# A change to a kernel

A Trainium2 kernel in raw Bass. Each change is traced through the code before it is run; then its result is given, and at the end why.

## The inputs

From the reference program:

~~~python
D_MODEL = 1024
BATCH = 1
SEQ = 256
DEPTH = 2
ROPE_THETA = 10000.0
LN_EPS = 1e-5
RMS_EPS = 1e-6
DEEPNORM_ALPHA = (2 * DEPTH) ** 0.25
DEEPNORM_BETA = (8 * DEPTH) ** -0.25
NEG_BIG = -1e30
FORCE_SCORE = 1e4
HEAD_DIM = 64
SWA_Q_HEADS = 8
SWA_KV_HEADS = 2
SWA_WINDOW = 128
NSA_Q_HEADS = 8
NSA_KV_HEADS = 2
NSA_CMP_LEN = 32
NSA_CMP_STRIDE = 16
NSA_CMP_HIDDEN = 128
NSA_SEL_LEN = 64
NSA_N_SEL = 16
NSA_WINDOW = 512
NSA_QUERY_BLOCK = 64
BAND_QUERY_BLOCK = 128
MIX0_WIDTH = (SWA_Q_HEADS + NSA_Q_HEADS) * HEAD_DIM
MIX0_SPLITS = (
    SWA_Q_HEADS * HEAD_DIM,
    SWA_KV_HEADS * HEAD_DIM,
    SWA_KV_HEADS * HEAD_DIM,
    NSA_Q_HEADS * HEAD_DIM,
    NSA_KV_HEADS * HEAD_DIM,
    NSA_KV_HEADS * HEAD_DIM,
    NSA_KV_HEADS * HEAD_DIM,
    NSA_KV_HEADS * HEAD_DIM,
    NSA_KV_HEADS * HEAD_DIM,
    NSA_KV_HEADS * HEAD_DIM,
    3 * NSA_Q_HEADS,
)
MIX0_IN = sum(MIX0_SPLITS)
MLA_HEADS = 16
MLA_NOPE = 64
MLA_ROPE = 32
MLA_V = 64
MLA_Q_LORA = 384
~~~

The reference program's inputs, by name, type and shape:

~~~text
x: float32 [1, 256, 1024]
swa_nsa_w_in: float32 [1, 1024, 2072]
swa_sinks: float32 [1, 8]
nsa_cmp_pe_k: float32 [1, 32, 64]
nsa_cmp_k_w1: float32 [1, 2048, 128]
nsa_cmp_k_w2: float32 [1, 128, 64]
nsa_cmp_pe_v: float32 [1, 32, 64]
nsa_cmp_v_w1: float32 [1, 2048, 128]
nsa_cmp_v_w2: float32 [1, 128, 64]
swa_nsa_w_out: float32 [1, 1024, 1024]
mla_w_in: float32 [1, 1024, 672]
mla_q_norm: float32 [1, 384]
mla_kv_norm: float32 [1, 256]
mla_w_uq: float32 [1, 384, 1536]
mla_w_ukv: float32 [1, 256, 2048]
mla_w_out: float32 [1, 1024, 1024]
ln_mix_g: float32 [2, 1024]
ln_mix_b: float32 [2, 1024]
ln_ffn_g: float32 [2, 1024]
ln_ffn_b: float32 [2, 1024]
router_w: float32 [2, 1024, 64]
router_bias: float32 [2, 64]
expert_w_gate: float32 [2, 64, 1024, 256]
expert_w_up: float32 [2, 64, 1024, 256]
expert_w_down: float32 [2, 64, 256, 1024]
shared_w_gate: float32 [2, 1024, 256]
shared_w_up: float32 [2, 1024, 256]
shared_w_down: float32 [2, 256, 1024]
~~~

## The kernel

This version passes the check below. Parts that the changes do not touch are left out, as marked.

~~~python
from contextlib import ExitStack
import numpy as np
import concourse.bass as bass
from concourse import mybir
F32 = mybir.dt.float32
F32R = mybir.dt.float32r
U32 = mybir.dt.uint32
ALU = mybir.AluOpType
ACT = mybir.ActivationFunctionType
AX_X = mybir.AxisListType.X
P = 128
S, D = 256, 1024
TC = S // P
KC = D // P
HD, HALF = 64, 32
G, R = 2, 4
# ... lines 17 to 21 left out
CMP_LEN, CMP_STRIDE, CMP_HID = 32, 16, 128
NCMP = (S - CMP_LEN) // CMP_STRIDE + 1
WINDOW = 128
MH, NOPE, ROPE, MV = 16, 64, 32, 64
DQK = NOPE + ROPE
QL, KVL = 384, 256
IN1 = QL + KVL + ROPE
NE, NG, EPG, TOPG, TOPK, DE = 64, 8, 8, 4, 6, 256
ROUTED_SCALE = 2.5
LN_EPS, RMS_EPS = 1e-5, 1e-6
ALPHA = (2 * 2) ** 0.25
THETA = 10000.0
NEG = -1e30
# ... lines 35 to 41 stand in the diff
K_COS1, K_SIN1, K_CCOS, K_CSIN, K_CADD, K_CMUL = 896, 960, 1024, 1088, 1152, 1182
NCONST = 1212
# ... lines 44 to 50 stand in the diff
def mixture_constants():
    c = np.zeros((P, NMOEC), np.float32)
# ... lines 53 to 59 stand in the diff
    c = np.zeros((P, NCONST), np.float32)
    q = np.arange(P)[:, None]
    k = np.arange(P)[None, :]
# ... lines 63 to 66 left out
    def table(pos, d):
        inv = np.float32(THETA) ** (np.float32(-2.0) * np.arange(d // 2, dtype=np.float32) / np.float32(d))
        ang = pos.astype(np.float32)[:, None] * inv.astype(np.float32)[None, :]
        return np.tile(np.cos(ang), 2), np.tile(np.sin(ang), 2)
# ... lines 71 to 85 left out
BOTH = dict(
# ... lines 87 to 95 stand in the diff
    + list(BOTH) + [f"{n}{L}" for L in range(2) for n in EACH]
# ... lines 97 to 104 left out
def bass_hybrid_block(nc, x, w_in0, sinks, pe_k, ck1, ck2, pe_v, cv1, cv2, w_out0, w_in1, q_norm,
                      kv_norm, w_uq, w_ukv, w_out1, ln_mix_g, ln_mix_b, ln_ffn_g, ln_ffn_b,
                      router_w, router_bias, e_gate, e_up, e_down, s_gate, s_up, s_down, const, moe_const, out):
    ctx = ExitStack()
    with ctx:
        def sb(name, cols):
            return ctx.enter_context(nc.sbuf_tensor(name, [P, cols], F32))
        sem = {n: ctx.enter_context(nc.semaphore(n)) for n in SEMS}
        cst = sb("cst", NCONST)
        xn = sb("x_rows", TC * D)
        at_room = (nc.sbuf_base + 31) // 32 * 32
# ... lines 116 to 124 stand in the diff
        arena = sb("arena", 10800)
        tmp = sb("tmp", 1280)
        rw = sb("rw", KC * NE)
        rbias = sb("rbias", NE)
        small = sb("small", 256)
        PS = [ctx.enter_context(nc.psum_tensor(f"psum{i}", [P, 1024], F32)) for i in range(4)]
        BANK = [PS[i // 2][:, 512 * (i % 2):512 * (i % 2) + 512] for i in range(8)]
        def v(ap, **k):
            names = list(k)
            return ap.rearrange("p (" + " ".join(names) + ") -> p " + " ".join(names), **k)
        ident = cst[:, K_ID:K_ID + P]
        xrow = v(xn[:, :], t=TC, d=D)
        xcol = v(xt, c=KC, t=S)
        slot = [ring[:, i * SLOT:(i + 1) * SLOT] for i in range(NSLOT)]
        lng, lnb = lnp[:, 0:D], lnp[:, D:2 * D]
        wout = v(wbig, c=KC, d=D)
        def expert(w):
            gu = w[:, 0:2 * KC * DE].rearrange("p (m c f) -> p c m f", m=2, c=KC)
# ... lines 143 to 168 left out
        last = slot[3]
# ... lines 170 to 183 left out
        uq = v(slot[2][:, 0:QL // P * MH * DQK], c=QL // P, n=MH * DQK)
# ... lines 185 to 193 left out
        ct1 = v(ct1_flat, c=5, t=S)
        RMS_PARTS = ((0, QL), (QL, QL + KVL))
        pt1 = arena[:, e0 + 5 * S:e0 + 5 * S + 1024]
# ... lines 197 to 214 stand in the diff
        rsb = v(arena[:, M0 + 256:M0 + 384], t=TC, e=NE)
        top8 = arena[:, M0 + 384:M0 + 512].rearrange("p (t g k) -> p t g k", t=TC, g=NG)
# ... lines 217 to 221 left out
        esc = v(arena[:, M0 + 640:M0 + 784], t=TC, k=72)
        epick = v(arena[:, M0 + 784:M0 + 928], t=TC, k=72)
# ... lines 224 to 239 stand in the diff
            branch, qc, g = (0, n // 2, n % 2) if n < 4 else (1 + m // 2 % 2, m // 4, m % 2)
            qb, kb, vc = [(0, 4, C_VA), (5, 9, C_VS), (5, 10, C_VW)][branch]
            rows = slice(HD * g, HD * g + HD)
# ... lines 243 to 275 left out
        def expert_gate_up(sp, L, k, e):
            load_gate_up(sp, slot[k], one(e_gate, L, e), one(e_up, L, e), sem[f"gu{k}_in{L}"])
        def expert_down(sp, L, k, e):
            load_down(sp, slot[k], one(e_down, L, e), sem[f"dn{k}_in{L}"])
# ... lines 280 to 302 stand in the diff
            load_expert(sp, L, 3, 3)
            sp.dma_start(mcon, moe_const).then_inc(sem["moec_in"], 16)
            sp.wait_ge(sem["lnmix_dve"], TC * (L + 1))
# ... lines 306 to 320 stand in the diff
        @block.sync
        def _(sp):
            def rows(w, c):
                return w.rearrange("(p c) n -> p c n", c=c)
# ... lines 325 to 342 left out
            sp.wait_ge(sem["gates_pe"], 1)
# ... lines 344 to 357 stand in the diff
            sp.dma_start(wout, w_out1[0].rearrange("(c p) n -> p c n", p=P)).then_inc(sem["wout_in"], 16)
# ... lines 359 to 363 left out
            load_expert(sp, 1, 1, 1)
# ... lines 365 to 371 stand in the diff
                sp.dma_start(orows[:, tc, :], xrow[:, tc, :]).then_inc(sem["out_done"], 16)
            sp.wait_ge(sem["out_done"], 16 * TC)
        def pe_columns(pe, st, tc, wait=None, base=0):
# ... lines 375 to 380 left out
                    mm.then_inc(sem["xt_pe"], 1)
        def columns_ready(eng, st, tc):
            eng.wait_ge(sem["xt_act"], 3 * st + 2 + tc)
            if tc:
                eng.wait_ge(sem["xt_dve"], st + 1)
# ... lines 386 to 400 left out
        def pe_attention(pe, L):
            units = UNITS[L]
            n = len(units)
            for u in range(n + 3):
# ... lines 405 to 420 left out
                if u >= 3:
# ... lines 422 to 433 left out
                    else:
                        ob = v(BANK[6 + U["qc"]][:, U["g"] * 256:U["g"] * 256 + 256], j=2, q=P)
                        for odd in range(2):
                            for c in range(U["qc"] + 1):
                                first = c == 0 and U["branch"] == 0
                                last = c == U["qc"] and (U["branch"] == 0 or U["branch"] == 2 and U["g"] == G - 1)
# ... lines 440 to 454 left out
        OUT = (PS[0], PS[3])
        def pe_out_part(pe, L, tc, steps_):
            for i in steps_:
                half, c = i // KC, i % KC
# ... lines 459 to 461 left out
                    mm.then_inc(sem["out_pe"], 1)
# ... lines 463 to 475 left out
        def pe_shared(pe, L):
            gu = v(wbig[:, 0:2 * KC * DE], m=2, c=KC, f=DE)
# ... lines 478 to 483 left out
                mm.then_inc(sem["sgu_pe"], 1)
# ... lines 485 to 491 left out
            pe.matmul(BANK[2][:, 2 * NE:3 * NE], ones, sel[:, 1, :], start=False, stop=True).then_inc(sem["rank_pe"], 1)
            for tc in range(TC):
                pe.wait_ge(sem["sh_dve"], TC * L + tc + 1)
                if tc:
                    pe.wait_ge(sem["rank_dve"], L + 1)
                for c in range(2):
                    mm = pe.transpose(BANK[3 - tc][:, c * P:(c + 1) * P], shh[tc][:, c:c + 2 * P - 1:2], ident)
# ... lines 499 to 604 stand in the diff
        @block.tensor
        def _(pe):
# ... lines 607 to 700 left out
            for c in range(5):
                for tc in range(TC):
                    o = (c % 2) * S + tc * P
                    if c < 3:
                        src = c1[:, tc, c:c + 3 * P - 2:3]
                    else:
                        src = c1[:, tc, QL + c - 3:QL + c - 3 + 2 * P - 1:2]
# ... lines 708 to 716 left out
            pe.wait_ge(sem["wuq_in"], 16)
# ... lines 718 to 754 left out
        def act_columns(act, st, after=None):
            for b in range(3):
                tc, c = b // 2, b % 2 * 4
                act.wait_ge(sem["xt_pe"], 4 * st + b + 1)
                nc.scalar.copy(xcol[:, c:c + 4, tc * P:(tc + 1) * P], v(BANK[b], c=4, t=P)).then_inc(sem["xt_act"], 1)
                if after and b:
                    after(b - 1)
# ... lines 762 to 768 stand in the diff
            for u in range(n + 2):
                if L == 0 and u == 7:
                    act.wait_ge(sem["cpt_pe"], 1)
                    nc.scalar.copy(cpt, v(BANK[6], u=4, q=P)).then_inc(sem["cpt_act"], 1)
                if u < n:
                    U = units[u]
# ... lines 775 to 786 left out
                if u >= 2:
                    U = units[u - 2]
# ... lines 789 to 792 left out
                    nc.scalar.copy(PTBUF[L][:, 0:R * w], PS[2][:, 0:R * w]).then_inc(sem["ptr_act"], 1)
        def act_logits(act, L):
            act.wait_ge(sem["logit_pe"], L * BOTH["logit_pe"] + 1)
            nc.scalar.activation(rs, v(BANK[0][:, 0:TC * NE], t=TC, e=NE), ACT.Exp, scale=-1.0).then_inc(sem["sig_act"], 1)
        def act_moe(act, L):
# ... lines 798 to 842 stand in the diff
            for i, n in enumerate(PARTS0):
                act.wait_ge(sem["proj_pe0"], 2 * i + 1)
                nc.scalar.copy(qkv[:, 0, n * 512:(n + 1) * 512], BANK[2 * n]).then_inc(sem["proj_act0"], 1)
# ... lines 846 to 890 left out
            for u in range(16):
                act.wait_ge(sem["qk_pe"], BOTH["qk_pe"] + u + 1)
                h = 2 * (u % 8)
                if u < 8:
                    nc.scalar.copy(kt1[0:NOPE, h:h + 2, :], v(BANK[u % 4][0:NOPE, :], h=2, t=S)).then_inc(sem["qk_act"], 1)
                else:
                    nc.scalar.copy(qt1[0:DQK, h:h + 2, :], v(BANK[u % 4][0:DQK, :], h=2, t=S)).then_inc(sem["qk_act"], 1)
            act_attention(act, 1)
# ... lines 899 to 919 stand in the diff
            pool.memset(kcmpt, 0.0).then_inc(sem["power_pool"], 1)
            pool.wait_ge(sem["hid_pe"], 1)
            pool.memset(last[:, 0:512], 0.0).then_inc(sem["zero_pool"], 1)
            pool.memset(last[:, 768:768 + 512], 0.0).then_inc(sem["zero_pool"], 1)
            pool.wait_ge(sem["power_pool"], 1)
            def roots(a, b, n=1):
                for i in range(a, b):
# ... lines 927 to 937 stand in the diff
            chain = [0]
            def link(ins):
                chain[0] += 1
                ins.then_inc(sem["dve_chain"], 1)
                dve.wait_ge(sem["dve_chain"], chain[0])
            marks = {}
            def mark(ins, name):
                ins.then_inc(sem[name], 1)
                marks[name] = marks.get(name, 0) + 1
# ... lines 947 to 950 left out
                dve.wait_ge(sem["xt_pe"], 4 * st + 4)
                mark(V.tensor_copy(xcol[:, 4:8, P:2 * P], v(BANK[3], c=4, t=P)), "xt_dve")
            def bc(ap, shape):
                return ap.to_broadcast(shape)
            def apply_rope(src, dsts, cos, sin, heads, half, done=None):
# ... lines 956 to 966 left out
                for a, b, (o1, o2), view in dsts:
                    V.tensor_tensor(o1, view(t[:, a:b, 0:half]), view(u[:, a:b, half:d]), ALU.subtract)
                    ins = V.tensor_tensor(o2, view(t[:, a:b, half:d]), view(u[:, a:b, 0:half]), ALU.add)
# ... lines 970 to 975 left out
            def inverse_root(issue):
                roots[0] += 1
                mark(issue(), "var_dve")
                dve.wait_ge(sem["root_pool"], roots[0])
# ... lines 980 to 996 stand in the diff
                    roots[0] += 1
                    mark(V.tensor_scalar(var[:, 0:1], mv[:, 1:2], LN_EPS, None, ALU.add), "var_dve")
# ... lines 999 to 1001 left out
            def attention(L):
                units = UNITS[L]
                n = len(units)
                for u in range(n + 3):
                    if u < n:
                        U = units[u]
# ... lines 1008 to 1014 left out
                        ins = V.scalar_tensor_tensor(s, sc, U["scale"], mask[:, None, :].to_broadcast([P, R, w]),
# ... lines 1016 to 1020 left out
                        if U["sink"]:
                            link(ins)
                            sk = nsink[:, u % 2 * R:(u % 2 + 1) * R]
                            ins = V.tensor_tensor(m, m, sk, ALU.min)
# ... lines 1025 to 1045 left out
            def compressed_softmax():
                c8, cm = cs[:, :, :, 0:NCMP], v(crec, t=TC, h=8)
                dve.wait_ge(sem["cexp_act"], 1)
                for tc in range(TC):
                    mul = cst[:, K_CMUL + tc * NCMP:K_CMUL + (tc + 1) * NCMP]
                    ins = V.tensor_tensor(cp[:, tc, :, 0:NCMP], c8[:, tc], mul[:, None, :].to_broadcast([P, 8, NCMP]), ALU.mult)
# ... lines 1052 to 1058 left out
            def normalise(L, U, u):
# ... lines 1060 to 1069 left out
                s = v(SBUFS[L][u % 3][:, 0:R * w], j=R, k=w)
                mark(V.tensor_tensor(s, s, r4[:, :, None].to_broadcast([P, R, w]), ALU.mult), "norm_dve")
# ... lines 1072 to 1078 stand in the diff
                dve.wait_ge(sem["router_in"], L * BOTH["router_in"] + 32)
                link(V.tensor_scalar(rs, rs, 1.0, None, ALU.add))
# ... lines 1081 to 1103 left out
                for tc in range(TC):
                    e3 = v(esc[:, tc, 0:NE], g=NG, k=EPG)
                    ins = V.tensor_tensor(e3, e3, gneg[:, tc, :, None].to_broadcast([P, NG, EPG]), ALU.add)
# ... lines 1107 to 1122 left out
            def moe(L):
                for tc in range(TC):
                    dve.wait_ge(sem["ssilu_act"], TC * L + tc + 1)
                    mark(V.tensor_tensor(shh[tc], ssg[tc], BANK[tc][:, DE:2 * DE], ALU.mult), "sh_dve")
                dve.wait_ge(sem["rank_pe"], L + 1)
# ... lines 1128 to 1134 stand in the diff
                    if not isinstance(i, int) or i:
                        dve.wait_ge(sem[f"slots_pe{L}"], i)
                    iota = mcon[:, None, None, bass.ds(i * NSLOT // NE * CAP + M_IOTA, CAP)]
                    mine = rank[:, :, bass.ds(i * NSLOT % NE, NSLOT), None]
                    V.tensor_tensor(onehot, iota.to_broadcast([P, TC, NSLOT, CAP]), mine.to_broadcast([P, TC, NSLOT, CAP]),
# ... lines 1140 to 1211 stand in the diff
            hv = [v(h, k=2, n=32)[:, :, 0:G * NCMP] for h in hidw]
            def windows():
                dve.wait_ge(sem["kcv_act"], 2)
                dve.wait_ge(sem["pet_act"], 1)
                for i in range(2):
                    for lh in range(2):
                        for g in range(G):
                            src = kcv[0:HD, 2 * i + g, lh * 16:lh * 16 + NCMP * CMP_STRIDE]\
# ... lines 1220 to 1286 left out
            for tc in range(TC):
                add = cst[:, K_CADD + tc * NCMP:K_CADD + (tc + 1) * NCMP]
# ... lines 1289 to 1362 left out
~~~

## The check

Each version is built for the chip and then run in the instruction-level simulator with its race detector on. The run must end, and the outputs must be finite and agree with the reference within bounds. A version can fail by a data race, a semaphore race, a deadlock, NaN or inf, wrong values, a read of memory that it has not written, or a refusal by the build. The simulator fills memory that was never written with NaN and refuses most reads of bytes that still belong to an earlier tile.

## Change 1, to the kernel above

~~~diff
--- before.py
+++ after.py
@@ -35,7 +35,6 @@
 LOWEST, PICKED = -3e38, 3e38
 GELU_C = 2.0 * float(np.sqrt(2.0 / np.pi))
 NSLOT = 4
-SUMS = 3
 NPAIR = NSLOT // 2
 SLOT = 3 * D * DE // P
 K_ID, K_CAUSAL, K_SWA, K_COS, K_SIN = 0, 128, 384, 640, 768
@@ -44,7 +43,6 @@
 CAP = 64
 M_BEFORE, M_ONES, M_IOTA, M_TOK, M_PASS = 0, 128, 256, 576, 578
 NMOEC = 581
-NOWHERE = 4096.0
 GROUPS = NE // NSLOT
 NBLK = 4
 BC = KC // NBLK
@@ -53,7 +51,7 @@
     c[:, M_BEFORE:M_BEFORE + P] = np.arange(P)[:, None] < np.arange(P)[None, :]
     c[:, M_ONES:M_ONES + P] = 1.0
     c[:, M_IOTA:M_IOTA + 320] = np.arange(320)[None, :]
-    c[:, M_TOK:M_TOK + TC] = np.arange(P)[:, None] + P * np.arange(TC)[None, :] - NOWHERE
+    c[:, M_TOK:M_TOK + TC] = np.arange(P)[:, None] + P * np.arange(TC)[None, :] + 1
     c[:, M_PASS:M_PASS + 3] = CAP * np.arange(1, 4)[None, :]
     return c
 def constants():
@@ -87,9 +85,9 @@
     ln_mix_in=32, ln_ffn_in=32, wout_in=16, shared_in=48, router_in=32, moec_in=16, qk_pe=6, qk_act=6, score_pe=12,
     max_dve=24, exp_act=12, ptr_pe=12, ptr_act=12, pv_pe=12, o_dve=4, norm_dve=12, out_pe=2, lnmix_dve=2, lnffn_dve=2,
     logit_pe=1, sig_act=1, gate_dve=1, sgu_pe=2, ssilu_act=2, sh_dve=2, sht_pe=2, sht_act=2, sdown_pe=2,
-    rank_pe=1, rank_dve=1, table_dve=1, groups_dve=1, acc_dve=2, **{f"sum{tc}{j}_in": 16 for tc in range(TC) for j in range(SUMS)}, xt_pe=8, xt_act=6, xt_dve=2)
+    rank_pe=1, rank_dve=1, table_dve=1, groups_dve=1, acc_pe=2, xt_pe=8, xt_act=6, xt_dve=2)
 EACH = ["pick_dve", "slots_pe", "gates_dve", "gather_pe", "xhi_act", "xlo_dve", "xg_act", "xg_dve",
-        "gu_pe", "silu_act", "h_dve", "ht_pe", "ht_act", "down_pe", "ya_act", "yd_dve"] + [f"scatter{k}_out" for k in range(NPAIR)] + [f"{part}{k}_in" for part in ("gu", "dn") for k in range(NSLOT)]
+        "gu_pe", "silu_act", "h_dve", "spread_dve", "ht_pe", "ht_act", "down_pe", "ya_act", "yd_dve", "comb_pe"] + [f"{part}{k}_in" for part in ("gu", "dn") for k in range(NSLOT)]
 SEMS = (
     ["const_in", "x_in", "cmpw_in", "small1_in"]
     + [f"win_in{c}" for c in range(4)]
@@ -116,9 +114,9 @@
         room = sb("room", KC * S + 8 * D)
         xt, wbig = room[:, 0:KC * S], room[:, KC * S:KC * S + 8 * D]
         xhi = nc.alloc_sbuf_tensor_at("x_high", [P, TC * D], F32R, offset=at_room + 8192 + 16384)\
-            .rearrange("p (t d) -> p t d", t=TC)
+            .rearrange("p (t c q) -> p t c q", t=TC, c=KC)
         xlo = nc.alloc_sbuf_tensor_at("x_low", [P, TC * D], F32R, offset=at_room + 8192 + 16384 + 8192)\
-            .rearrange("p (t d) -> p t d", t=TC)
+            .rearrange("p (t c q) -> p t c q", t=TC, c=KC)
         ring = sb("ring", NSLOT * SLOT)
         lnp = sb("lnp", 2 * D)
         at_arena = (nc.sbuf_base + 31) // 32 * 32
@@ -197,18 +195,20 @@
         krt = arena[0:ROPE, e0 + 5 * S + 1024:e0 + 5 * S + 1024 + S]
         s1 = [xt[:, 0:1024], xt[:, 1024:2048], arena[:, e0:e0 + 1024]]
         attot = [xcol, v(slot[3][:, MH * S:MH * S + TC * D], c=KC, t=S)]
-        acc = v(arena[:, 0:TC * D], t=TC, d=D)
-        ys = [arena[:, 2048 + i * D:2048 + (i + 1) * D] for i in range(NPAIR)]
+        yhi = nc.alloc_sbuf_tensor_at("y_high", [P, D], F32R, offset=at_arena)[:, :]
+        ylo = nc.alloc_sbuf_tensor_at("y_low", [P, D], F32R, offset=at_arena + 4 * D)[:, :]
+        spread = nc.alloc_sbuf_tensor_at("spread", [P, NPAIR * S], F32R, offset=at_arena + 4 * 3584)\
+            .rearrange("p (j t) -> p j t", j=NPAIR)
         shh = [arena[:, 2048 + i * DE:2048 + (i + 1) * DE] for i in range(2)]
         ssg = [arena[:, 2560 + i * DE:2560 + (i + 1) * DE] for i in range(2)]
         sht = [v(arena[:, 3072 + i * 256:3328 + i * 256], c=2, t=P) for i in range(2)]
         shared_down = arena[:, 4096:4096 + DE // P * D]
-        hh = [arena[:, 6144 + i * DE:6144 + (i + 1) * DE] for i in range(NPAIR)]
-        ht = [v(arena[:, 6656 + i * 256:6656 + (i + 1) * 256], c=2, t=P) for i in range(NPAIR)]
+        hh = v(arena[:, 6144:6144 + DE], c=2, q=P)
+        ht = v(arena[:, 6656:6656 + 256], c=2, t=P)
         sg = arena[:, 7168:7168 + DE]
         onehot = nc.alloc_sbuf_tensor_at("onehot", [P, TC * NSLOT * CAP], F32R, offset=at_arena + 4 * 7424)\
             .rearrange("p (t e s) -> p t e s", t=TC, e=NSLOT)
-        xg = v(xt, c=KC, s=NSLOT * CAP)
+        xg = [v(buf, c=KC, s=NSLOT * CAP) for buf in (xt, wbig[:, 0:2048])]
         M0 = 8192
         gate = v(arena[:, M0:M0 + TC * NE], t=TC, e=NE)
         rs = v(arena[:, M0 + 128:M0 + 256], t=TC, e=NE)
@@ -224,16 +224,13 @@
         gsum = arena[:, M0 + 928:M0 + 930]
         most, over = arena[:, M0 + 930:M0 + 931], arena[:, M0 + 931:M0 + 934]
         sel = v(arena[:, M0 + 944:M0 + 1072], t=TC, e=NE)
-        pre = [v(arena[:, M0 + 128 + i * 128:M0 + 256 + i * 128], t=TC, e=NE) for i in range(2)]
         rank = v(arena[:, M0 + 1072:M0 + 1200], t=TC, e=NE)
-        table = v(arena[:, M0 + 1200:M0 + 1456], t=TC, e=NE, n=2)
+        table = nc.alloc_sbuf_tensor_at("table", [P, TC * NE * 3], F32R, offset=at_arena + 4 * (M0 + 1200))\
+            .rearrange("p (t e n) -> p t e n", t=TC, e=NE)
         gslot = v(arena[:, M0 + 1968:M0 + 1972], k=NPAIR, n=2)
         mcon = arena[:, M0 + 1984:M0 + 1984 + NMOEC]
-        rows_all = ctx.enter_context(nc.sbuf_tensor("rows", [P, NPAIR], U32))
-        rows_u = [rows_all[:, i:i + 1] for i in range(NPAIR)]
         more_groups = ctx.enter_context(nc.sbuf_tensor("more_groups", [P, 1], U32))
-        yd = [nc.dram_tensor(f"y_rows_dram{L}", [TOPK * S, D], F32).ap() for L in range(2)]
-        ysum = [v(slot[3], j=TOPK, d=D), v(wbig[:, 0:TOPK * D], j=TOPK, d=D)]
+        ACC = (PS[2], PS[3])
         PARTS0 = (2, 0, 1, 3)
         def unit0(n):
             m = n - 4
@@ -280,23 +277,19 @@
         def load_expert(sp, L, k, e):
             expert_gate_up(sp, L, k, e)
             expert_down(sp, L, k, e)
+        def pass_groups(eng):
+            more = eng.value_load(more_groups[0:1, 0:1], min_val=0, max_val=3 * GROUPS // 2)
+            return more * 2 + GROUPS, more + (GROUPS // 2 - 1)
         def refills(sp, L):
-            n_groups = sp.value_load(more_groups[0:1, 0:1], min_val=0, max_val=3 * GROUPS) + GROUPS
-            def group(i, first):
+            n_groups = pass_groups(sp)[0]
+            with sp.Fori(0, n_groups - 1) as i:
                 for j in range(NPAIR):
                     sp.wait_ge(sem[f"gu_pe{L}"], (i * NPAIR + j + 1) * 2)
                     for k in (2 * j, 2 * j + 1):
                         expert_gate_up(sp, L, k, ((i + 1) * NSLOT + k) % NE)
-                    if not first or j:
-                        sp.wait_ge(sem[f"down_pe{L}"], (i * NPAIR + j) * 2)
-                        for k in (2 * (1 - j), 2 * (1 - j) + 1):
-                            expert_down(sp, L, k, ((i + j) * NSLOT + k) % NE)
-            group(0, True)
-            with sp.Fori(1, n_groups - 1) as i:
-                group(i, False)
-            sp.wait_ge(sem[f"down_pe{L}"], (n_groups - 1) * NPAIR * 2)
-            for k in (NSLOT - 2, NSLOT - 1):
-                expert_down(sp, L, k, NE - NSLOT + k)
+                    sp.wait_ge(sem[f"down_pe{L}"], (i * NPAIR + j + 1) * 2)
+                    for k in (2 * j, 2 * j + 1):
+                        expert_down(sp, L, k, ((i + 1) * NSLOT + k) % NE)
         def mixture_loads(sp, L):
             sp.wait_ge(sem["out_pe"], TC * (L + 1))
             load_shared(sp, L)
@@ -306,15 +299,6 @@
             norm_loads(sp, "ln_ffn_in", ln_ffn_g, ln_ffn_b, L)
             sp.wait_ge(sem["groups_dve"], L + 1)
             refills(sp, L)
-        def sum_loads(sp, L):
-            n_groups = sp.value_load(more_groups[0:1, 0:1], min_val=0, max_val=3 * GROUPS) + GROUPS
-            for k in range(NPAIR):
-                sp.wait_ge(sem[f"scatter{k}_out{L}"], n_groups * 16)
-            src = yd[L].rearrange("(j t p) d -> t p j d", j=TOPK, t=TC)
-            for tc in range(TC):
-                for j in range(SUMS):
-                    ranks = slice(j * TOPK // SUMS, (j + 1) * TOPK // SUMS)
-                    sp.dma_start(ysum[tc][:, ranks, :], src[tc][:, ranks, :]).then_inc(sem[f"sum{tc}{j}_in"], 16)
         WIN_PARTS = (1, 2, 2, 3)
         def win_part(c):
             return min((c + 1) // 2, 3)
@@ -344,14 +328,14 @@
             for k in range(3):
                 load_expert(sp, 0, k, k)
             mixture_loads(sp, 0)
-            sum_loads(sp, 0)
-            n_groups = sp.value_load(more_groups[0:1, 0:1], min_val=0, max_val=3 * GROUPS) + GROUPS
-            sp.wait_ge(sem["down_pe0"], n_groups * NPAIR * 2)
+            n_groups = pass_groups(sp)[0]
+            sp.wait_ge(sem["down_pe0"], n_groups * NPAIR * 2 - 2)
             sp.dma_start(win1, rows(w_in1[0], KC)).then_inc(sem["win1_in"], 16)
-            sp.dma_start(uq, rows(w_uq[0], QL // P)).then_inc(sem["wuq_in"], 16)
             sp.dma_start(ukv, rows(w_ukv[0], KVL // P)).then_inc(sem["wukv_in"], 16)
             sp.wait_ge(sem["gate_dve"], 1)
             router_loads(sp, 1)
+            sp.wait_ge(sem["acc_pe"], 1)
+            sp.dma_start(uq, rows(w_uq[0], QL // P)).then_inc(sem["wuq_in"], 16)
             sp.wait_ge(sem["lnffn_dve"], TC)
             sp.dma_start(lnp[:, 0:QL], q_norm.partition_broadcast(P)[:, 0, :]).then_inc(sem["small1_in"], 16)
             sp.dma_start(lnp[:, QL:QL + KVL], kv_norm.partition_broadcast(P)[:, 0, :]).then_inc(sem["small1_in"], 16)
@@ -365,7 +349,6 @@
             sp.wait_ge(sem["qk_pe"], BOTH["qk_pe"] + 16)
             load_expert(sp, 1, 0, 0)
             mixture_loads(sp, 1)
-            sum_loads(sp, 1)
             orows = out[0].rearrange("(t p) d -> p t d", p=P)
             for tc in range(TC):
                 sp.wait_ge(sem["lnffn_dve"], BOTH["lnffn_dve"] + tc + 1)
@@ -499,106 +482,126 @@
                 mm.then_inc(sem["sht_pe"], 1)
         def pe_shared_down(pe, L, tc):
             pe.wait_ge(sem["sht_act"], TC * (L + 1))
-            if tc:
-                pe.wait_ge(sem["acc_dve"], TC * L + tc)
             dn = v(shared_down, c=DE // P, d=D)
             for half in range(2):
                 for c in range(2):
-                    mm = pe.matmul(PS[3][:, half * 512:(half + 1) * 512], sht[tc][:, c, :],
-                                   dn[:, c, half * 512:(half + 1) * 512], start=c == 0, stop=c == 1)
-            mm.then_inc(sem["sdown_pe"], 1)
-        def groups(eng, L, group):
-            n_groups = eng.value_load(more_groups[0:1, 0:1], min_val=0, max_val=3 * GROUPS) + GROUPS
-            group(0, True, False)
-            with eng.Fori(1, n_groups - 1) as i:
-                group(i, False, False)
-            group(n_groups - 1, False, True)
+                    pe.matmul(ACC[tc][:, half * 512:(half + 1) * 512], sht[tc][:, c, :],
+                              dn[:, c, half * 512:(half + 1) * 512], start=c == 0, stop=False)
+        def groups(eng, group):
+            n_groups, rounds = pass_groups(eng)
+            group(0, 0, False)
+            with eng.Fori(0, rounds) as r:
+                group(r * 2 + 1, 1, False)
+                group(r * 2 + 2, 0, False)
+            group(n_groups - 1, 1, True)
             return n_groups
-        def pe_gather(pe, L, i):
-            pe.wait_ge(sem[f"pick_dve{L}"], i + 1)
-            if isinstance(i, int) and i == 0:
-                pe.wait_ge(sem[f"xlo_dve{L}"], TC)
+        def pe_gather_chunk(pe, dst, c):
+            for tc in range(TC):
+                for part in (xhi, xlo):
+                    mm = pe.matmul(dst, part[:, tc, c, :], onehot[:, tc, :, :].rearrange("p e s -> p (e s)"),
+                                   start=tc == 0 and part is xhi, stop=tc == TC - 1 and part is xlo)
+            return mm
+        def pe_gather_first(pe, L):
+            pe.wait_ge(sem[f"pick_dve{L}"], 1)
+            pe.wait_ge(sem[f"xlo_dve{L}"], TC)
             for b in range(NBLK):
-                done, eng = i * 2 + b // 2, "xg_dve" if b % 2 else "xg_act"
-                if not isinstance(i, int) or i or b >= 2:
-                    pe.wait_ge(sem[f"{eng}{L}"], done)
+                if b >= 2:
+                    pe.wait_ge(sem[f"{'xg_dve' if b % 2 else 'xg_act'}{L}"], 2)
                 for cc in range(BC):
-                    c = b * BC + cc
-                    for tc in range(TC):
-                        for part in (xhi, xlo):
-                            mm = pe.matmul(BANK[b % 2][:, cc * 256:(cc + 1) * 256], part[:, tc, c:c + (P - 1) * KC + 1:KC],
-                                           onehot[:, tc, :, :].rearrange("p e s -> p (e s)"),
-                                           start=tc == 0 and part is xhi, stop=tc == TC - 1 and part is xlo)
-                mm.then_inc(sem[f"gather_pe{L}"], 1)
-        def pe_slots(pe, L, i):
-            if not isinstance(i, int) or i:
-                pe.wait_ge(sem[f"gates_dve{L}"], i)
+                    mm = pe_gather_chunk(pe, BANK[b % 2][:, cc * 256:(cc + 1) * 256], b * BC + cc)
+                mm.then_inc(sem[f"gather_pe{L}"], 2)
+        def pe_gather(pe, L, i, c):
+            if c == 0:
+                pe.wait_ge(sem[f"pick_dve{L}"], i + 1)
+            if c % 2:
+                pe.wait_ge(sem[f"xg_act{L}"], i * 4 + (c + 1) // 2)
+            elif c % 4:
+                pe.wait_ge(sem[f"xg_dve{L}"], i * 4 + c // 2)
+            pe_gather_chunk(pe, BANK[3][:, 0:256], c).then_inc(sem[f"gather_pe{L}"], 1)
+        def pe_slots(pe, L, i, p=None):
+            if p is None:
+                pe.wait_ge(sem["table_dve"], L + 1)
+                pe.wait_ge(sem[f"xg_act{L}"], 4)
+            else:
+                pe.wait_ge(sem[f"ya_act{L}"], p)
+                pe.wait_ge(sem[f"yd_dve{L}"], p)
             for j in range(NPAIR):
                 for tc in range(TC):
-                    pick = onehot[:, tc, 2 * j:2 * j + 2, :].rearrange("p e s -> p (e s)").bitcast(F32)
-                    mm = pe.matmul(BANK[5][:, 4 * j:4 * j + 4], pick, table[:, tc, bass.ds((i * NSLOT + 2 * j) % NE, 2), :],
-                                   start=tc == 0, stop=tc == TC - 1)
+                    mm = pe.matmul(BANK[0][:, 6 * j:6 * j + 6], onehot[:, tc, 2 * j:2 * j + 2, :].rearrange("p e s -> p (e s)"),
+                                   table[:, tc, bass.ds((i * NSLOT + 2 * j) % NE, 2), :], start=tc == 0, stop=tc == TC - 1)
             mm.then_inc(sem[f"slots_pe{L}"], 1)
-        def pe_gate_up(pe, L, i, j):
+        def pe_gate_up(pe, L, i, j, odd, last):
             p = i * NPAIR + j
             for k in (2 * j, 2 * j + 1):
                 pe.wait_ge(sem[f"gu{k}_in{L}"], (i + 1) * 32)
             if j == 0:
-                pe.wait_ge(sem[f"xg_act{L}"], (i + 1) * 2)
-                pe.wait_ge(sem[f"xg_dve{L}"], (i + 1) * 2)
-            if not isinstance(i, int) or i:
-                pe.wait_ge(sem[f"h_dve{L}"], p - 1)
+                pe.wait_ge(sem[f"xg_act{L}"], (i + 1) * 4)
+                pe.wait_ge(sem[f"xg_dve{L}"], (i + 1) * 4)
+            if not isinstance(p, int) or p:
+                pe.wait_ge(sem[f"h_dve{L}"], p)
             for c in range(KC):
                 for e in range(2):
                     k = 2 * j + e
-                    mm = pe.matmul(BANK[2 + j][CAP * e:CAP * e + CAP, :], xg[:, c, k * CAP:(k + 1) * CAP],
+                    mm = pe.matmul(BANK[2][CAP * e:CAP * e + CAP, :], xg[odd][:, c, k * CAP:(k + 1) * CAP],
                                    expert(slot[k])[0][:, c], start=c == 0, stop=c == KC - 1)
                     if c == KC - 1:
                         mm.then_inc(sem[f"gu_pe{L}"], 1)
-        def pe_down(pe, L, p, i, j, early=False):
+                if c % 2 and not last:
+                    pe_gather(pe, L, i + 1, 4 * j + c // 2)
+        def pe_down(pe, L, p, i, j, last):
             pe.wait_ge(sem[f"ht_act{L}"], p + 1)
             for k in (2 * j, 2 * j + 1):
                 pe.wait_ge(sem[f"dn{k}_in{L}"], (i + 1) * 16)
-            if early:
-                pe.wait_ge(sem["acc_dve"], TC * (L + 1))
-            else:
-                pe.wait_ge(sem[f"ya_act{L}"], p)
-                pe.wait_ge(sem[f"yd_dve{L}"], p)
+            pe.wait_ge(sem[f"gates_dve{L}"], i + 1 + (j if not last else 0))
             for half in range(2):
                 for c in range(2):
                     for e in range(2):
-                        mm = pe.matmul(PS[3][CAP * e:CAP * e + CAP, half * 512:(half + 1) * 512], ht[j][:, c, CAP * e:CAP * e + CAP],
+                        mm = pe.matmul(PS[0][CAP * e:CAP * e + CAP, half * 512:(half + 1) * 512], ht[:, c, CAP * e:CAP * e + CAP],
                                        expert(slot[2 * j + e])[1][:, c, half * 512:(half + 1) * 512], start=c == 0, stop=c == 1)
                         if half and c:
                             mm.then_inc(sem[f"down_pe{L}"], 1)
-        def pe_turn(pe, L, p, j, early=False):
+        def pe_turn(pe, L, p, i, j, last):
+            if not last:
+                pe.wait_ge(sem[f"xg_dve{L}"], (i + 1) * 4 + 2 * j + 2)
             pe.wait_ge(sem[f"h_dve{L}"], p + 1)
-            if not early:
-                pe.wait_ge(sem[f"ht_act{L}"], p)
             for c in range(2):
-                mm = pe.transpose(BANK[4][:, c * P:(c + 1) * P], hh[j][:, c:c + 2 * P - 1:2], ident)
+                mm = pe.transpose(BANK[3][:, c * P:(c + 1) * P], hh[:, c, :], ident)
             mm.then_inc(sem[f"ht_pe{L}"], 1)
+        def pe_combine(pe, L, p, j, tc, last=False):
+            if tc == 0:
+                pe.wait_ge(sem[f"ya_act{L}"], p + 1)
+                pe.wait_ge(sem[f"yd_dve{L}"], p + 1)
+                pe.wait_ge(sem[f"spread_dve{L}"], p + 1)
+            for half in range(2):
+                for part in (yhi, ylo):
+                    mm = pe.matmul(ACC[tc][:, half * 512:(half + 1) * 512], spread[:, j, tc * P:(tc + 1) * P],
+                                   part[:, half * 512:(half + 1) * 512], start=False, stop=last and part is ylo)
+            if last:
+                mm.then_inc(sem["acc_pe"], 1)
+            elif tc:
+                mm.then_inc(sem[f"comb_pe{L}"], 1)
         def pe_experts(pe, L):
-            pe_gather(pe, L, 0)
+            pe_gather_first(pe, L)
             pe_shared_down(pe, L, 0)
-            pe.wait_ge(sem["table_dve"], L + 1)
             pe_slots(pe, L, 0)
-            def group(i, first, last):
-                pe_gate_up(pe, L, i, 0)
-                if first:
-                    pe_shared_down(pe, L, 1)
-                else:
-                    pe_down(pe, L, i * NPAIR - 1, i - 1, 1)
-                pe_turn(pe, L, i * NPAIR, 0, early=first)
-                pe_gate_up(pe, L, i, 1)
-                if not last:
-                    pe_gather(pe, L, i + 1)
-                pe_down(pe, L, i * NPAIR, i, 0, early=first)
-                pe_turn(pe, L, i * NPAIR + 1, 1)
-                if not last:
-                    pe_slots(pe, L, i + 1)
-            n_groups = groups(pe, L, group)
-            pe_down(pe, L, n_groups * NPAIR - 1, n_groups - 1, 1)
+            def group(i, odd, last):
+                for j in range(NPAIR):
+                    p = i * NPAIR + j
+                    pe_gate_up(pe, L, i, j, odd, last)
+                    if j and not last:
+                        pe_slots(pe, L, i + 1, p)
+                    first = isinstance(p, int) and p == 0
+                    if first:
+                        pe_shared_down(pe, L, 1)
+                    else:
+                        pe_combine(pe, L, p - 1, 1 - j, 0)
+                    pe_turn(pe, L, p, i, j, last)
+                    if not first:
+                        pe_combine(pe, L, p - 1, 1 - j, 1)
+                    pe_down(pe, L, p, i, j, last)
+            n_groups = groups(pe, group)
+            for tc in range(TC):
+                pe_combine(pe, L, n_groups * NPAIR - 1, 1, tc, True)
         def pe_moe_steps(pe, L):
             pe_shared(pe, L)
             pe_experts(pe, L)
@@ -762,7 +765,7 @@
         def act_x_high(act, L, tc):
             act.wait_ge(sem["lnmix_dve"], TC * L + tc + 1)
             act.wait_ge(sem["out_pe"], TC * (L + 1))
-            nc.scalar.copy(xhi[:, tc, :], xrow[:, tc, :]).then_inc(sem[f"xhi_act{L}"], 1)
+            nc.scalar.copy(xhi[:, tc, :, :], xrow[:, tc, :].rearrange("p (q c) -> p c q", c=KC)).then_inc(sem[f"xhi_act{L}"], 1)
         def act_attention(act, L):
             units = UNITS[L]
             n = len(units)
@@ -798,45 +801,41 @@
             for tc in range(TC):
                 act.wait_ge(sem["sgu_pe"], TC * L + tc + 1)
                 nc.scalar.activation(ssg[tc], BANK[tc][:, 0:DE], ACT.Silu).then_inc(sem["ssilu_act"], 1)
-            def x_gathered(i, b):
-                act.wait_ge(sem[f"gather_pe{L}"], i * NBLK + b + 1)
-                if not isinstance(i, int) or i:
-                    act.wait_ge(sem[f"gu_pe{L}"], i * NPAIR * 2)
-                nc.scalar.copy(xg[:, b * BC:(b + 1) * BC, :], v(BANK[b % 2], c=BC, s=NSLOT * CAP)).then_inc(sem[f"xg_act{L}"], 1)
-            def y_half(p, i, j):
+            def x_gathered(i, c, odd):
+                act.wait_ge(sem[f"gather_pe{L}"], i * KC + c + 1)
+                act.wait_ge(sem[f"gu_pe{L}"], (i - 1) * NPAIR * 2)
+                nc.scalar.copy(xg[odd][:, c, :], BANK[3][:, 0:256]).then_inc(sem[f"xg_act{L}"], 1)
+            def y_high(p):
                 act.wait_ge(sem[f"down_pe{L}"], (p + 1) * 2)
-                if not isinstance(i, int) or i:
-                    act.wait_ge(sem[f"scatter{j}_out{L}"], i * 16)
-                nc.scalar.copy(ys[j][:, 0:512], PS[3][:, 0:512]).then_inc(sem[f"ya_act{L}"], 1)
-            def silu(p, j):
+                if not isinstance(p, int) or p:
+                    act.wait_ge(sem[f"comb_pe{L}"], p)
+                nc.scalar.copy(yhi, PS[0][:, :]).then_inc(sem[f"ya_act{L}"], 1)
+            def silu(p):
                 act.wait_ge(sem[f"gu_pe{L}"], (p + 1) * 2)
                 if not isinstance(p, int) or p:
                     act.wait_ge(sem[f"h_dve{L}"], p)
-                nc.scalar.activation(sg, BANK[2 + j][:, 0:DE], ACT.Silu).then_inc(sem[f"silu_act{L}"], 1)
-            def turned(p, i, j):
+                nc.scalar.activation(sg, BANK[2][:, 0:DE], ACT.Silu).then_inc(sem[f"silu_act{L}"], 1)
+            def turned(p):
                 act.wait_ge(sem[f"ht_pe{L}"], p + 1)
-                if not isinstance(i, int) or i:
-                    act.wait_ge(sem[f"down_pe{L}"], (p - 1) * 2)
-                nc.scalar.copy(ht[j], v(BANK[4][:, 0:2 * P], c=2, t=P)).then_inc(sem[f"ht_act{L}"], 1)
-            act.wait_ge(sem["sgu_pe"], TC * (L + 1))
+                if not isinstance(p, int) or p:
+                    act.wait_ge(sem[f"down_pe{L}"], p * 2)
+                nc.scalar.copy(ht, v(BANK[3][:, 0:2 * P], c=2, t=P)).then_inc(sem[f"ht_act{L}"], 1)
             for tc in range(TC):
                 act.wait_ge(sem["sht_pe"], TC * L + tc + 1)
                 nc.scalar.copy(sht[tc], v(BANK[3 - tc][:, 0:2 * P], c=2, t=P)).then_inc(sem["sht_act"], 1)
             for b in (0, 2):
-                x_gathered(0, b)
-            def group(i, first, last):
-                silu(i * NPAIR, 0)
-                if not first:
-                    y_half(i * NPAIR - 1, i - 1, 1)
-                turned(i * NPAIR, i, 0)
-                silu(i * NPAIR + 1, 1)
-                if not last:
-                    for b in (0, 2):
-                        x_gathered(i + 1, b)
-                y_half(i * NPAIR, i, 0)
-                turned(i * NPAIR + 1, i, 1)
-            n_groups = groups(act, L, group)
-            y_half(n_groups * NPAIR - 1, n_groups - 1, 1)
+                act.wait_ge(sem[f"gather_pe{L}"], (b + 1) * BC)
+                nc.scalar.copy(xg[0][:, b * BC:(b + 1) * BC, :], v(BANK[b % 2], c=BC, s=NSLOT * CAP)).then_inc(sem[f"xg_act{L}"], BC)
+            def group(i, odd, last):
+                for j in range(NPAIR):
+                    p = i * NPAIR + j
+                    if not last:
+                        x_gathered(i + 1, 4 * j, 1 - odd)
+                        x_gathered(i + 1, 4 * j + 2, 1 - odd)
+                    silu(p)
+                    turned(p)
+                    y_high(p)
+            groups(act, group)
         @block.scalar
         def _(act):
             act_columns(act, 0)
@@ -899,21 +898,6 @@
             act_columns(act, 3, lambda tc: act_x_high(act, 1, tc))
             act_logits(act, 1)
             act_moe(act, 1)
-        def pool_moe(pool, L):
-            def scatter(p, j):
-                pool.wait_ge(sem[f"ya_act{L}"], p + 1)
-                pool.wait_ge(sem[f"yd_dve{L}"], p + 1)
-                pool.nop(nofuse=True)
-                pool.wait_ge(sem["groups_dve"], L + 1)
-                pool.indirect_dma_start(
-                    out=yd[L], out_offset=bass.IndirectOffsetOnAxis(ap=rows_u[j], axis=0),
-                    in_=ys[j], in_offset=None,
-                    bounds_check=TOPK * S - 1, oob_is_err=False).then_inc(sem[f"scatter{j}_out{L}"], 16)
-            def group(i, first, last):
-                for j in range(NPAIR):
-                    scatter(i * NPAIR + j, j)
-            pool.wait_ge(sem["groups_dve"], L + 1)
-            groups(pool, L, group)
         @block.gpsimd
         def _(pool):
             pool.memset(power, -0.5).then_inc(sem["power_pool"], 1)
@@ -927,11 +911,9 @@
                     pool.wait_ge(sem["var_dve"], i + 1)
                     pool.tensor_tensor(root[:, 0:n], var[:, 0:n], power[:, 0:n], ALU.pow).then_inc(sem["root_pool"], 1)
             roots(0, 2)
-            pool_moe(pool, 0)
             roots(2, 4)
             roots(4, 6, 2)
             roots(6, 8)
-            pool_moe(pool, 1)
             roots(8, 10)
         @block.vector
         def _(dve):
@@ -980,17 +962,11 @@
             def layer_norm(L, part):
                 dve.wait_ge(sem[f"ln_{part}_in"], 32 * (L + 1))
                 for tc in range(TC):
-                    if part == "mix":
-                        dve.wait_ge(sem["out_pe"], L * BOTH["out_pe"] + tc + 1)
+                    summed = OUT[tc] if part == "mix" else ACC[tc]
+                    done = "out_pe" if part == "mix" else "acc_pe"
+                    dve.wait_ge(sem[done], L * TC + tc + 1)
                     r = xrow[:, tc, :]
-                    if part == "mix":
-                        link(V.scalar_tensor_tensor(r, r, ALPHA, OUT[tc][:, :], ALU.mult, ALU.add))
-                    else:
-                        dve.wait_ge(sem["acc_dve"], TC * (L + 1))
-                        for j in range(TOPK):
-                            if j % (TOPK // SUMS) == 0:
-                                dve.wait_ge(sem[f"sum{tc}{j * SUMS // TOPK}_in"], 16 * (L + 1))
-                            link(V.tensor_tensor(r, r if j else acc[:, tc, :], ysum[tc][:, j, :], ALU.add))
+                    link(V.scalar_tensor_tensor(r, r, ALPHA, summed[:, :], ALU.mult, ALU.add))
                     V.bn_stats(stats[:, 0:6], r[:, 0:512])
                     link(V.bn_stats(stats[:, 6:12], r[:, 512:1024]))
                     link(V.bn_aggr(mv, stats))
@@ -1072,7 +1048,8 @@
             def x_low(L):
                 for tc in range(TC):
                     dve.wait_ge(sem[f"xhi_act{L}"], tc + 1)
-                    V.tensor_tensor(xlo[:, tc, :], xrow[:, tc, :], xhi[:, tc, :].bitcast(F32), ALU.subtract)\
+                    V.tensor_tensor(xlo[:, tc, :, :], xrow[:, tc, :].rearrange("p (q c) -> p c q", c=KC),
+                                    xhi[:, tc, :, :].bitcast(F32), ALU.subtract)\
                         .then_inc(sem[f"xlo_dve{L}"], 1)
             def routing(L):
                 dve.wait_ge(sem["sig_act"], L * BOTH["sig_act"] + 1)
@@ -1128,7 +1105,7 @@
                 link(V.tensor_reduce(most, BANK[2][:, 2 * NE:3 * NE], AX_X, ALU.max))
                 link(V.tensor_tensor(over, most.to_broadcast([P, 3]), mcon[:, M_PASS:M_PASS + 3], ALU.is_gt))
                 link(V.tensor_reduce(most, over, AX_X, ALU.add))
-                mark(V.tensor_scalar(more_groups[:, :], most, float(GROUPS), None, ALU.mult), "groups_dve")
+                mark(V.tensor_scalar(more_groups[:, :], most, float(GROUPS // 2), None, ALU.mult), "groups_dve")
                 link(V.scalar_tensor_tensor(rank, v(BANK[2][:, 0:2 * NE], t=TC, e=NE), 1.0, sel, ALU.add, ALU.mult))
                 mark(V.tensor_scalar(rank, rank, 1.0, None, ALU.subtract), "rank_dve")
                 def pick(i):
@@ -1140,72 +1117,54 @@
                                     ALU.is_equal).then_inc(sem[f"pick_dve{L}"], 1)
                 def gates_in(i):
                     dve.wait_ge(sem[f"slots_pe{L}"], i + 1)
-                    if not isinstance(i, int) or i:
-                        dve.wait_ge(sem[f"h_dve{L}"], i * NPAIR)
-                    for j in range(NPAIR):
-                        for e in range(2):
-                            ins = V.tensor_copy(gslot[CAP * e:CAP * e + CAP, j, :],
-                                                BANK[5][CAP * e:CAP * e + CAP, 4 * j + 2 * e:4 * j + 2 * e + 2])
+                    got = BANK[0][:, 0:6 * NPAIR].rearrange("p (j e n) -> p j e n", j=NPAIR, e=2)
+                    for e in range(2):
+                        half = slice(CAP * e, CAP * e + CAP)
+                        V.tensor_copy(gslot[half, :, 1], got[half, :, e, 2])
+                        ins = V.tensor_reduce(gslot[half, :, 0], got[half, :, e, 0:2], AX_X, ALU.add)
                     ins.then_inc(sem[f"gates_dve{L}"], 1)
-                def x_gathered(i, b):
-                    dve.wait_ge(sem[f"gather_pe{L}"], i * NBLK + b + 1)
-                    if not isinstance(i, int) or i:
-                        dve.wait_ge(sem[f"gu_pe{L}"], i * NPAIR * 2)
-                    V.tensor_copy(xg[:, b * BC:(b + 1) * BC, :], v(BANK[b % 2], c=BC, s=NSLOT * CAP)).then_inc(sem[f"xg_dve{L}"], 1)
+                def x_gathered(i, c, odd):
+                    dve.wait_ge(sem[f"gather_pe{L}"], i * KC + c + 1)
+                    dve.wait_ge(sem[f"gu_pe{L}"], (i - 1) * NPAIR * 2)
+                    V.tensor_copy(xg[odd][:, c, :], BANK[3][:, 0:256]).then_inc(sem[f"xg_dve{L}"], 1)
                 def gated(p, i, j):
                     dve.wait_ge(sem[f"gates_dve{L}"], i + 1)
-                    if not isinstance(i, int) or i:
-                        dve.wait_ge(sem[f"scatter{j}_out{L}"], i * 16)
-                    V.tensor_scalar(rows_u[j], gslot[:, j, 1:2], NOWHERE, None, ALU.add)
                     dve.wait_ge(sem[f"silu_act{L}"], p + 1)
-                    if not isinstance(i, int) or i:
-                        dve.wait_ge(sem[f"ht_pe{L}"], p - 1)
-                    V.scalar_tensor_tensor(hh[j], sg, gslot[:, j, 0:1], BANK[2 + j][:, DE:2 * DE],
+                    if not isinstance(p, int) or p:
+                        dve.wait_ge(sem[f"ht_pe{L}"], p)
+                    byc = lambda a: a.rearrange("p (q c) -> p c q", c=2)
+                    V.scalar_tensor_tensor(hh, byc(sg), gslot[:, j, 0:1], byc(BANK[2][:, DE:2 * DE]),
                                            ALU.mult, ALU.mult).then_inc(sem[f"h_dve{L}"], 1)
-                def y_half(p, i, j):
-                    dve.wait_ge(sem[f"down_pe{L}"], (p + 1) * 2)
-                    if not isinstance(i, int) or i:
-                        dve.wait_ge(sem[f"scatter{j}_out{L}"], i * 16)
-                    V.tensor_copy(ys[j][:, 512:1024], PS[3][:, 512:1024]).then_inc(sem[f"yd_dve{L}"], 1)
-                def add_shared(tc):
-                    dve.wait_ge(sem["sdown_pe"], TC * L + tc + 1)
-                    V.scalar_tensor_tensor(acc[:, tc, :], xrow[:, tc, :], ALPHA, PS[3][:, :], ALU.mult, ALU.add)\
-                        .then_inc(sem["acc_dve"], 1)
+                    if not isinstance(p, int) or p >= 2:
+                        dve.wait_ge(sem[f"comb_pe{L}"], p - 1)
+                    V.tensor_scalar(spread[:, j, :], mcon[:, M_IOTA + 1:M_IOTA + 1 + S], gslot[:, j, 1:2], None,
+                                    ALU.is_equal).then_inc(sem[f"spread_dve{L}"], 1)
+                def y_low(p):
+                    dve.wait_ge(sem[f"ya_act{L}"], p + 1)
+                    V.tensor_tensor(ylo, PS[0][:, :], yhi.bitcast(F32), ALU.subtract).then_inc(sem[f"yd_dve{L}"], 1)
                 settle("rank_dve")
                 pick(0)
-                src = sel
-                for i in range(6):
-                    w, dst = 1 << i, pre[i % 2]
-                    V.tensor_copy(dst[:, :, 0:w], src[:, :, 0:w])
-                    link(V.tensor_tensor(dst[:, :, w:], src[:, :, w:], src[:, :, 0:NE - w], ALU.add))
-                    src = dst
-                link(V.tensor_tensor(pre[0], src, sel, ALU.subtract))
                 tok = mcon[:, M_TOK:M_TOK + TC]
-                V.tensor_copy(table[:, :, :, 0], gate)
-                for tc in range(TC):
-                    ins = V.tensor_scalar(table[:, tc, :, 1], pre[0][:, tc, :], float(S), tok[:, tc:tc + 1], ALU.mult, ALU.add)
-                mark(ins, "table_dve")
+                link(V.tensor_copy(table[:, :, :, 0], gate))
+                V.tensor_tensor(table[:, :, :, 1], gate, table[:, :, :, 0].bitcast(F32), ALU.subtract)
+                mark(V.tensor_copy(table[:, :, :, 2], tok[:, :, None].to_broadcast([P, TC, NE])), "table_dve")
                 for b in (1, 3):
-                    x_gathered(0, b)
-                add_shared(0)
+                    dve.wait_ge(sem[f"gather_pe{L}"], (b + 1) * BC)
+                    V.tensor_copy(xg[0][:, b * BC:(b + 1) * BC, :], v(BANK[b % 2], c=BC, s=NSLOT * CAP)).then_inc(sem[f"xg_dve{L}"], BC)
                 gates_in(0)
-                def group(i, first, last):
-                    if not last:
-                        pick(i + 1)
-                    gated(i * NPAIR, i, 0)
-                    if first:
-                        add_shared(1)
-                    else:
-                        y_half(i * NPAIR - 1, i - 1, 1)
-                    gated(i * NPAIR + 1, i, 1)
-                    if not last:
-                        for b in (1, 3):
-                            x_gathered(i + 1, b)
-                    y_half(i * NPAIR, i, 0)
-                    if not last:
-                        gates_in(i + 1)
-                n_groups = groups(dve, L, group)
-                y_half(n_groups * NPAIR - 1, n_groups - 1, 1)
+                pick(1)
+                def group(i, odd, last):
+                    for j in range(NPAIR):
+                        p = i * NPAIR + j
+                        if not last:
+                            x_gathered(i + 1, 4 * j + 1, 1 - odd)
+                            x_gathered(i + 1, 4 * j + 3, 1 - odd)
+                        gated(p, i, j)
+                        if j and not last:
+                            gates_in(i + 1)
+                            pick(i + 2)
+                        y_low(p)
+                groups(dve, group)
             dve.wait_ge(sem["x_in"], 32)
             mark(V.tensor_scalar(nsink, sinkb, -1.0, None, ALU.mult), "sink_dve")
             columns(0)
~~~

### Trace

1. Hunks in order. Constants: `SUMS` and `NOWHERE` go; `M_TOK` becomes token + 1. Semaphores: `acc_dve`, the sum and the scatter ones go; `acc_pe`, `spread_dve`, `comb_pe` come. `xhi`/`xlo` become `[t, c, q]`. Arena: `yhi`, `ylo`, `spread`, single `hh`/`ht`, three-column F32R `table`, second `xg` in `wbig[:, 0:2048]`. `ACC = (PS[2], PS[3])`. SP: refills rewritten, `win1`/`ukv` gated at `n_groups * NPAIR * 2 - 2`, `uq` behind `acc_pe`. PE: gather interleaved with gate/up in BANK[3], slots in BANK[0], down in PS[0], combine into `ACC`. ACT and DVE: matching evacuations. Pool: scatter removed. The ffn norm reads `ACC[tc]`.

2. Arena floats. `yhi` 0..1024, `ylo` 1024..2048, `shh` 2048..2560, `ssg` 2560..3072, `sht` 3072..3584, `spread` 3584..4096, `shared_down` 4096..6144, `hh` 6144..6400, `ht` 6656..6912, `sg` 7168..7424, `onehot` 7424..7936. `table` has 2*64*3 = 384 floats: M0+1200..M0+1584; the next printed name is `gslot` at M0+1968. No overlap is visible.

3. Room. `xt` is 8192 bytes and `xhi` starts at 8192+16384, which is `wbig` float 4096. `xg[1]` is `wbig` 0..2048 and overwrites the shared gate weights. Are they still being read? The first copy there waits for `gather_pe` of group 1, issued after `pe_shared` on PE, where matmuls complete in order. Safe.

4. Group count. `most` is 0..3 and `more_groups` = 8 * most, so `n_groups` = 16, 32, 48 or 64, and rounds = more + 7. With more = 0, group 0 runs, then r = 0..6 gives 1..14, then 15 with odd = 1. Parity alternates 0,1,0,...,1. At more = 24 the bound 3*16//2 = 24 holds. `pick(i + 2)` at i = n-2 builds one extra one-hot: i = 64 reads iota 256..320, the end of the 320 values. It waits `slots_pe >= 64`, which slots 0..63 supply. No hang.

5. First gather. b = 0..3 raises `gather_pe` to 2, 4, 6, 8. ACT waits 2 and 6, DVE 4 and 8, each adding BC = 2, so the totals are 4 and 4. PE at b = 2 waits `xg_act >= 2` and at b = 3 `xg_dve >= 2`. The counts fit. These engine increments have step 2; the Trainium skill's overview says compute semaphores increment by 1. Is 2 refused? The printed code has no case to settle it and the skill gives no refusal message; this stays a risk.

6. BANK[3] in group i = 0. Chunk 0 of group 1: the previous content is `sht` tc 0, and `pe_shared_down` waited for `sht_act`. Chunk 1 waits `xg_act >= 5`, chunk 2 `xg_dve >= 5`, chunk 3 `xg_act >= 6`. `pe_turn` waits `xg_dve >= 4+0+2 = 6`, so chunk 3 has been read. Chunk 4 has no wait of its own, but `pe_down(0)` waited `ht_act >= 1`, so the turned data has been read. Chunk 5 waits `xg_act >= 7`, chunk 6 `xg_dve >= 7`, chunk 7 `xg_act >= 8`; the turn waits `xg_dve >= 8`. A middle trip i = 5 has the same shape with base 24. In the last group no chunks run, and the preceding down covers the bank. PSUM access alternates properly.

7. `xg` reuse. `x_gathered(i+1)` waits `gu_pe >= i*4`: groups 0..i-1 are finished, and the same-parity buffer was last read by group i-1. Group 1 waits 0 and its buffer is fresh. Gate/up waits both counts at (i+1)*4.

8. PS[0]. `pe_slots(0)` waits `xg_act >= 4`, so BANK[0] is free. BANK[1]'s DVE read is covered by `xg_dve >= 4` before the first down. Slots(i+1) at p = 2i+1 waits `ya_act >= p` and `yd_dve >= p`, so y of p-1 is out. `pe_down` for j = 1 waits `gates_dve >= i+2`, so the slot reads are done; in the last group it waits n, the total. At j = 0, p = 2i: could y(p-1) still sit in PS[0]? `pe_combine(p-1, tc 0)` already waited ya and yd >= p. Covered.

9. SBUF handoffs. `yhi`: ACT waits `comb_pe >= p`, raised p times by combines 0..p-1, which themselves follow `yd_dve`. `ylo` follows `ya_act`. `spread[j]` waits `comb_pe >= p-1`, so combine p-2 is done. `hh` waits `ht_pe >= p`, `ht` waits `down_pe >= 2p`, `sg` waits `h_dve >= p`. `gslot`: `gates_in` drops its `h_dve` wait and now overwrites what `gated(p)` reads. Both are DVE instructions in one strict FIFO, this is write-after-read, and the Trainium skill warns of read-after-write there. The order appears to hold, though whether the detector wants a semaphore is not shown.

10. Cycle check at p = 2i+1. PE: gate_up with chunks, slots, combine 0, turn, combine 1, down. ACT: chunks 4 and 6, silu, turned, y_high. DVE: chunks 5 and 7, gated, gates_in, pick, y_low. The silu needs gate_up; gated needs silu; slots needs only y(p-1); the turn needs h; the down needs turned and gates_in; y_high needs the down and comb(p-1). Every wait points backwards. SP waits `gu_pe`, then `down_pe`, per pair, and PE needs those weights only in the next group.

11. ACC. Shared down has `start=c == 0, stop=False` per half, each its own bank, with M = 128 over all quadrants. No later start touches banks 4..7, so the accumulation rule of the Trainium skill's PSUM page is kept. Final combines raise `acc_pe` once per tc; the norm waits L*TC+tc+1. `ALPHA * r + ACC` equals the old sum.

12. Values. Iota columns +1..+256 are 1..256; table column 2 is token + 1, and an empty slot gives 0, matching none. Gate high and low are summed by `tensor_reduce` over `got[half, :, e, 0:2]`, where stationary columns 64e..64e+63 belong to expert e. Two adjacent slices of six columns hold j = 0 and 1; the second start clears bits only after the first group is complete. `(q c)` indexing of `xhi` and `hh` reproduces the old strides KC and 2.

13. F32R operands: `table`, `spread`, `yhi`, `ylo` are written as F32R by ACT or DVE before matmul reads them. `table_dve` follows all three columns, and the subtraction reading column 0 is linked.

14. SP tail. `down_pe0 >= 4n-2` means pair 0 of the last group is done, so slots 0 and 1 are free; `uq` in slot 2 waits `acc_pe`. The placements of `win1` (5376 floats, under SLOT 6144) and `ukv` are left out. The layer-1 projection's bank order against the `ACC[1]` read is also left out.

15. Weighing. No printed line yields a fault. The riskiest new access is the second pair's down over slot results in BANK[0], closed by `pe.wait_ge(sem[f"gates_dve{L}"], i + 1 + (j if not last else 0))`. Residual risks are the increments by 2, the unsemaphored `gslot` overwrite and the hidden placements. The forecast is a pass.

Verdict before the run: it passes the check (chance of passing: 77 in 100).

### Result

The version failed with a data race.

~~~text
RaceCondition: Single-core race (core 0)
WRITE(arena) without proper synchronization with prior op READ(arena) which is DVE instruction #246, but this WRITE is only synchronized with DVE instructions through #243.
Prior Instruction I-3963 : DVE TensorScalarPtr out=[dt.float32r@spread_53_set+256:[[512, 128], [1, 256]]] in=[dt.float32@arena_set+10433:[[10800, 128], [1, 256]], dt.float32@arena_set+10163:[[10800, 128], [1, 1]]] op0=AluOpType.is_equal reverse0=False op1=AluOpType.bypass reverse1=False apply_transpose=False is_tensor_scalar_addr=False is_scalar_tensor_tensor=False is_tensor_tensor_scan=False negate_second_output=False  update:S[spread_dve0]++1
Current Instruction I-3965 : DVE TensorCopy wait:S[slots_pe0]>=2 out=[dt.float32@arena_set+10161:[[10800, 64], [2, 2]]] in=[dt.float32@psum0_set+2:[[1024, 64], [6, 2]]] 
~~~

## Trying a fix

Step 9 named this: `gates_in` overwrites `gslot` after losing its `h_dve` wait. DVE #246 is the `spread` comparison of pair 1, reading float 10163; the copy of group 1 writes from 10161, synchronised only through #243. A wait on `spread_dve` covers both reads in `gated`.

~~~diff
--- before.py
+++ after.py
@@ -1117,4 +1117,6 @@
                                     ALU.is_equal).then_inc(sem[f"pick_dve{L}"], 1)
                 def gates_in(i):
+                    if not isinstance(i, int) or i:
+                        dve.wait_ge(sem[f"spread_dve{L}"], i * NPAIR)
                     dve.wait_ge(sem[f"slots_pe{L}"], i + 1)
                     got = BANK[0][:, 0:6 * NPAIR].rearrange("p (j e n) -> p j e n", j=NPAIR, e=2)
~~~

`gates_in(i)` follows the spreads of pairs 0 to 2i-1, so `spread_dve` reaches exactly `i * NPAIR`, and the multiply that reads `gslot` comes before its pair's spread. For group 1 the count is 2, already issued, so no cycle arises. Restoring `h_dve` alone would leave #246 uncovered. Other printed reuses have waits. What remains is risk in hidden placements, layer 1 bank use and later groups that the stopped run never reached. Chance of passing: 86 in 100.

The patched version passed the check.

The run confirms that ordering `gates_in` behind `spread_dve` removes the race and that no deadlock follows; the patched version was not run on a chip. It cures the fault with a real order from the last reader to the overwrite. It gives up only the freedom of the group's slot copy to start while the spread just before it is unfinished.

## Why change 1 failed

The message sets the rule: here a VectorE write after a VectorE read needs a semaphore path from that read or from a later compute instruction of the same queue, or an explicit drain between them. The passing kernel had one, `dve.wait_ge(sem[f"h_dve{L}"], i * NPAIR)`, counted by the last reader of `gslot`. Whether a chip would be harmed is open: the Trainium skill's VectorE page shows that queue order does not secure a read after a write, but this is the reverse case.

The trace in hindsight. Step 9 found the pair and closed it wrongly: "Both are DVE instructions in one strict FIFO, this is write-after-read ... The order appears to hold". FIFO issue was taken as completion, although the step admitted that the detector's demand was unknown.

The printed code pointed the other way. The change deleted a wait that guarded this very overwrite, and it also put the `spread` read after the `h_dve` increment, so even the old wait would no longer have covered every reader. The PE offers no substitute: `pe_slots(1)` follows chunk 6, which waited `xg_dve` >= 7, and `combine` and `pe_turn` of that pair, with their waits on `spread_dve` >= 1 and `h_dve` >= 2, come after the slots. No path leads from the j = 1 reads to the overwrite.

Step 5 left increments of BC = 2 as a risk; the patched version keeps them and passes, so the check accepts them. Step 15 then named the BANK[0] reuse as riskiest, although it was closed, above the `gslot` overwrite, which was not. Its sentence "No printed line yields a fault" was false: the new `gates_in` and `gated` are both printed, and the forecast of a pass rested on it.

To carry over. When a change deletes a wait before a same-engine overwrite, or adds a reader after the increment which that wait counted, list every reader of the old bytes and find a semaphore path to the write from the last one or from a later compute instruction of its queue, or an explicit drain between them. Queue order on VectorE does not satisfy this checker.
